# A change to a kernel

A Trainium2 kernel in raw Bass. Each change is traced through the code before it is run; then its result is given, and at the end why.

## The inputs

From the reference program:

~~~python
D_MODEL = 1024
BATCH = 1
SEQ = 1024
DEPTH = 1
DEC_BATCH = 1
DEC_SEQ = 2048
PAST_LEN = 128
N_META = 16
GRID_W = 64
Q_BLOCK = 128
ROPE_THETA = 10000.0
NORM_EPS = 1e-6
GQA_HEADS = 8
GQA_KV_HEADS = 2
GQA_HEAD_DIM = 64
GQA_WIDTH = GQA_HEADS * GQA_HEAD_DIM
MLA_HEADS = 8
MLA_Q_RANK = 256
MLA_KV_RANK = 128
MLA_NOPE_DIM = 64
MLA_ROPE_DIM = 32
MLA_V_DIM = 64
MLA_QK_DIM = MLA_NOPE_DIM + MLA_ROPE_DIM
MLA_WIDTH = MLA_HEADS * MLA_V_DIM
D_MIX = GQA_WIDTH + MLA_WIDTH
IN_SPLITS = (GQA_HEADS * GQA_HEAD_DIM,
             GQA_KV_HEADS * GQA_HEAD_DIM,
             GQA_KV_HEADS * GQA_HEAD_DIM,
             MLA_Q_RANK,
             MLA_KV_RANK,
             MLA_ROPE_DIM)
D_IN = 512 + 128 + 128 + 256 + 128 + 32
IN_SPLIT_POINTS = (512, 640, 768, 1024, 1152)
N_GROUPS = 4
EXPERTS_PER_GROUP = 8
N_EXPERTS = N_GROUPS * EXPERTS_PER_GROUP
TOP_K = 2
D_EXPERT = 256
MOE_BLOCK = 128
kernel_name = "hymba_gqa_mla_hier_moe_encoder"
~~~

The reference program's inputs, by name, type and shape:

~~~text
x_prompt: float32 [1, 1024, 1024]
x_sample: float32 [1, 2048, 1024]
meta_tokens: float32 [16, 1024]
norm_mix_g: float32 [1, 1024]
w_in: float32 [1, 1024, 1184]
gqa_q_norm_g: float32 [1, 64]
gqa_k_norm_g: float32 [1, 64]
mla_q_norm_g: float32 [1, 256]
mla_kv_norm_g: float32 [1, 128]
w_mla_q_up: float32 [1, 256, 768]
w_mla_kv_up: float32 [1, 128, 1024]
gqa_out_norm_g: float32 [1, 512]
mla_out_norm_g: float32 [1, 512]
w_out: float32 [1, 1024, 1024]
norm_ffn_g: float32 [1, 1024]
w_router_group: float32 [1, 1024, 4]
b_router_group: float32 [1, 4]
w_router_expert: float32 [1, 1024, 32]
b_router_expert: float32 [1, 32]
w_expert_gate: float32 [1, 32, 1024, 256]
w_expert_up: float32 [1, 32, 1024, 256]
w_expert_down: float32 [1, 32, 256, 1024]
norm_final_g: float32 [1024]
~~~

## The kernel

This version passes the check below. Parts that the changes do not touch are left out, as marked.

~~~python
import numpy as np
import concourse.bass as bass
from concourse import mybir
from contextlib import ExitStack
F32 = mybir.dt.float32
F32R = mybir.dt.float32r
I32 = mybir.dt.int32
U32 = mybir.dt.uint32
ALU = mybir.AluOpType
ACT = mybir.ActivationFunctionType
AX = mybir.AxisListType
P = 128
D = 1024
KC = D // P
SEQ, DEC_SEQ, META = 1024, 2048, 16
TOK = SEQ + DEC_SEQ
KEYS = TOK + META
TILES = TOK // P
SUP = 4
W = SUP * P
EPS = 1e-6
GH, GKV, GD = 8, 2, 64
MH, QR, KVR, ND, RD, VD = 8, 256, 128, 64, 32, 64
# ... lines 24 to 31 left out
PAIRS = GH // 2
NV = PAIRS + MH
VC = 2 * VD
# ... lines 35 to 40 left out
def stage_project(nc, t):
# ... lines 42 to 45 left out
    with ExitStack() as ctx:
        def sb(name, shape, dt=F32):
            return ctx.enter_context(nc.sbuf_tensor("a_" + name, shape, dt))
        def ps(name, shape):
            return ctx.enter_context(nc.psum_tensor("a_" + name, shape, F32))
        def sem(name):
            return ctx.enter_context(nc.semaphore("a_" + name))
        w_hi = sb("w_hi", [P, KC, D_PAD], F32R)
        w_lo = sb("w_lo", [P, KC, D_PAD], F32R)
# ... lines 55 to 57 left out
        ident = sb("ident", [P, P])
# ... lines 59 to 88 left out
        vst_g = sb("vst_g", [P, 2, BT, PAIRS, VC])
        vst_m = sb("vst_m", [P, BT, MH, VC])
# ... lines 91 to 103 left out
        w_raw = stage[:, 0:KC * D_PAD].rearrange("p (c n) -> p c n", c=KC)
# ... lines 105 to 108 left out
        w_loaded = [sem(f"w_loaded{c}") for c in range(KC // 2)]
# ... lines 110 to 112 left out
        w_rounded, w_rest = sem("w_rounded"), sem("w_rest")
# ... lines 114 to 130 left out
        def count(units, kinds):
            return sum(kind in kinds for kind, _ in units)
# ... lines 133 to 154 left out
        def _(sp):
            def load_x(T):
                sp.dma_start(x[:, :], t["xall"][bass.ds(T * P, P), :]).then_inc(x_loaded, 16)
# ... lines 158 to 254 left out
            def body(g, first, last):
                for k in range(4):
# ... lines 257 to 266 left out
                    if k % 2 == 1:
                        B = batch_of(g, k, first)
# ... lines 269 to 284 left out
        def _(pool):
            def v_copy(T, s, b, j):
                pool.wait_ge(z_ready, 3 * T + 2)
# ... lines 288 to 298 stand in the diff
            def body(g, first, last):
# ... lines 300 to 309 left out
        def _(act):
# ... lines 311 to 345 left out
            def mla_out(B):
                units = FIRST if B is None else FULL
                wait_stored_m(act, B)
                for u, (kind, j) in enumerate(units):
# ... lines 350 to 355 left out
                    if kind == "n":
                        nc.scalar.activation(qn_hi[:, pair, :].bitcast(F32R), two, ACT.Copy, scale=MSCALE).then_inc(mla_a, 1)
                    elif kind == "k" and B is None:
                        nc.scalar.activation(mk_hi[:, pair, P:P + META].bitcast(F32R), two[:, :, 0:META], ACT.Copy).then_inc(mla_a, 1)
                    elif kind == "k":
# ... lines 361 to 367 stand in the diff
            x_stats(0, 0)
            act.wait_ge(setup, 16 * 6)
            for c in range(KC):
                act.wait_ge(w_loaded[c // 2], 16)
                nc.scalar.activation(w_hi[:, c, :], w_raw[:, c, :], ACT.Copy, scale=g_mix[:, c:c + 1]).then_inc(w_rounded, 1)
# ... lines 373 to 398 left out
        def _(dve):
# ... lines 400 to 459 left out
            def mla_out(B):
# ... lines 461 to 465 left out
                for u, (kind, j) in enumerate(units):
# ... lines 467 to 472 left out
                    two = psX[:, u % 2, :].rearrange("p (a n) -> p a n", a=2)
# ... lines 474 to 482 stand in the diff
                        i = nc.vector.tensor_tensor(mk_lo[:, pair, c].bitcast(F32R), src, mk_hi[:, pair, c], ALU.subtract)
# ... lines 484 to 515 left out
            def body(g, first, last):
                for k in range(4):
# ... lines 518 to 521 left out
                    if k % 2 == 1:
                        B = batch_of(g, k, first)
# ... lines 524 to 538 left out
        def _(pe):
# ... lines 540 to 595 left out
            def body(g, first, last):
                for k in range(4):
# ... lines 598 to 600 left out
                    if k % 2 == 1:
                        mla(batch_of(g, k, first), T - 2)
                    tr(T - 1, 1 - s, some_before=not (first and k == 0))
# ... lines 604 to 610 stand in the diff
        def ps(name, shape):
            return ctx.enter_context(nc.psum_tensor("b_" + name, shape, F32))
        def sem(name):
            return ctx.enter_context(nc.semaphore("b_" + name))
        PROMPT, SAMPLE, META_S = META, META + SEQ, META + TOK
        KT = KCOLS
        q0 = [sb(f"q0_{s}", [P, TOK], F32R) for s in range(2)]
# ... lines 618 to 639 stand in the diff
        mx_s = sb("mx_s", [P, DEC_SEQ // P, len(CUT_S)])
        mx_p = sb("mx_p", [P, SEQ // P, len(CUT_P)])
# ... lines 642 to 648 stand in the diff
        ident_loaded = sem("ident_loaded")
# ... lines 650 to 652 left out
        ld_p = [sem("prompt_loaded0"), sem("prompt_loaded1")]
# ... lines 654 to 659 stand in the diff
        ot_ready = sem("ot_ready")
        t_psum = sem("t_psum")
        t_free = sem("t_free")
        o_ready = sem("o_ready")
        o_stored = [sem("o_stored0"), sem("o_stored1")]
        m_psum = sem("m_psum")
# ... lines 666 to 672 stand in the diff
        ITEMS = []
        BLOCKS_END = []
# ... lines 675 to 681 left out
        NI = len(ITEMS)
        NB = len(BLOCKS_END)
        END_OF = {j: b for b, (j, _) in enumerate(BLOCKS_END)}
# ... lines 685 to 687 left out
        for first, tiles, at, cuts in ((SEQ // P, DEC_SEQ // P, SAMPLE, CUT_S), (0, SEQ // P, 0, CUT_P)):
            for i in range(tiles):
# ... lines 690 to 701 stand in the diff
        HEADS = GH + MH
        def loads_seen(i, gqa, part):
# ... lines 704 to 707 left out
        def slot_of(s, j):
            return (s * NI + j) % NP
        def reuse(s, j):
            back = 2 * NI % NP
            return back if s == 0 and j < back else NP
# ... lines 713 to 734 left out
        def _(sp):
            def load(h, i, s, gqa, part):
# ... lines 737 to 740 left out
                def dma(dst, src):
                    sp.dma_start(dst.bitcast(F32), src).then_inc(sm, 16)
# ... lines 743 to 751 left out
                else:
# ... lines 753 to 760 left out
                    dma(k1[s][0:ND, k], t["KML"][rk, k])
                    dma(k1[s][ND:QKD, k], t["KRL"][:, k])
# ... lines 763 to 779 stand in the diff
            sp.wait_ge(cleared, 1)
            for s in range(2):
# ... lines 782 to 787 stand in the diff
                more = not isinstance(h, int) or h + 2 < HEADS
                kind = gqa if not isinstance(h, int) else h + 2 < GH
                if more:
                    sp.wait_ge(pv_done, h * NI + SAMPLE_LAST + 1 + NP)
                    load(h + 2, i + 1, s, kind, "s")
                row(h + 1, 1 - s, nxt)
                if more:
                    sp.wait_ge(pv_done, h * NI + NI + NP)
                    sp.sem_inc(carrier, 1)
                    load(h + 2, i + 1, s, kind, "p")
                o_store(sp, h, NB - 1)
# ... lines 799 to 806 stand in the diff
                nc.gpsimd.tensor_tensor(p_lo[:, slot, :], prob[:, slot, :], p_hi[:, slot, :].bitcast(F32),
                                        ALU.subtract).then_inc(lo_ready, 1)
# ... lines 809 to 849 stand in the diff
                act.wait_ge(o_stored[b], 16 * (HEADS * NB // 2 + 1))
# ... lines 851 to 875 stand in the diff
                nc.vector.tensor_reduce(nmx[:, 0:SEQ // P], mx_p[:, :, :], AX.X, ALU.max, negate=True)
# ... lines 877 to 912 stand in the diff
            nc.vector.tensor_tensor(pair_id[:, :], ident[:, 0:VD], ident[:, VD:2 * VD], ALU.add)
# ... lines 914 to 931 stand in the diff
                        if j == FINISH_AT:
                            finish(h + 1)
                        if j == ROW_AT:
# ... lines 935 to 945 stand in the diff
        def _(pe):
            def qk(h, s, gqa, j):
                qc, kc, kn, _, _, _ = ITEMS[j]
                pe.wait_ge(p_ready, h * NI + j + 1)
                q, k = slice(qc, qc + W), slice(kc, kc + kn)
                passes = ([(k0, q0, P), (k1, q1, GD + 1)] if gqa else
                          [(k0, q0, QKD + 1), (k0, q1, QKD), (k1, q0, QKD)])
                for n, (kk, qq, r) in enumerate(passes):
# ... lines 954 to 1007 stand in the diff
            for u in range(NU):
# ... lines 1009 to 1012 left out
            pe.wait_ge(row_loaded, 16)
# ... lines 1014 to 1022 stand in the diff
                if UNITS[u][0] == 0 and UNITS[u][3] == 0:
                    pe.wait_ge(ld_p[1 - s], loads_seen(i1, nxt, "p"))
                unit(h + 1, 1 - s, nxt, u)
            def head(h, i, s, gqa, nxt, last):
                i1 = i + s
                for j in range(R, NI):
                    qk(h, s, gqa, j)
                    units = () if last else UNIT_AT.get(j, ())
                    for u in units[:1]:
# ... lines 1032 to 1041 stand in the diff
                    pe.wait_ge(row_loaded, 16 * h + 32)
                for j in range(R):
# ... lines 1044 to 1059 stand in the diff
        def ps(name, shape):
            return ctx.enter_context(nc.psum_tensor("c_" + name, shape, F32))
        def sem(name):
# ... lines 1063 to 1076 stand in the diff
        junk = sb("junk", [P, D])
# ... lines 1078 to 1081 left out
        oT = sb("oT", [P, KC, P])
        oT_hi = sb("oT_hi", [P, 2, KC, P], F32R)
        oT_lo = sb("oT_lo", [P, 2, KC, P], F32R)
# ... lines 1085 to 1092 left out
        psY = ps("psY", [P, 2, 512])
# ... lines 1094 to 1100 stand in the diff
        x_loaded = [sem("x_loaded0"), sem("x_loaded1")]
        ostd_ready, orr_ready, os_ready = sem("ostd_ready"), sem("orr_ready"), sem("os_ready")
        oT_psum, oT_ready, hi_ready, lo_ready = sem("oT_psum"), sem("oT_ready"), sem("hi_ready"), sem("lo_ready")
# ... lines 1104 to 1107 left out
        N = TILES
# ... lines 1109 to 1119 left out
        def at_least(T, n):
            return not isinstance(T, int) or T >= n
# ... lines 1122 to 1124 left out
        def _(sp):
            def load_o(T, s):
# ... lines 1127 to 1143 stand in the diff
            def store(T, j, s):
# ... lines 1145 to 1161 left out
        def _(act):
# ... lines 1163 to 1181 left out
            def h_stats(T, s):
                act.drain()
                act.wait_ge(h2_ready, T + 1)
                nc.scalar.activation(junk[:, :], h2[:, s, :], ACT.Square, accum_out=hss[:, s:s + 1])
# ... lines 1186 to 1199 stand in the diff
                if below(T, N - 1):
# ... lines 1201 to 1206 left out
        def _(dve):
# ... lines 1208 to 1219 left out
            def h_out(T, j, s):
# ... lines 1221 to 1223 left out
                    dve.wait_ge(h_stored[s], 32 * j)
# ... lines 1225 to 1230 stand in the diff
                nc.vector.scalar_tensor_tensor(u2[:, s, :], h2[:, s, :], hr[:, s:s + 1], g_ffn[:, :],
                                               ALU.mult, ALU.mult).then_inc(u2_ready, 1)
            def uT_out(T):
                dve.wait_ge(uT_psum, T + 1)
                nc.vector.tensor_copy(uT[:, :, :], psU[:, :, :].rearrange("p b (c n) -> p (b c) n", n=P)).then_inc(uT_ready, 1)
            def lg_out(T):
                dve.wait_ge(r_psum, T + 1)
                nc.vector.tensor_scalar(lg[0:NR, :], psR[:, 0:P], b_r[:, 0:1], None, ALU.add).then_inc(lg_ready, 1)
# ... lines 1239 to 1257 stand in the diff
                if at_least(T, 2):
# ... lines 1259 to 1263 left out
                if below(T, N - 1):
# ... lines 1265 to 1281 stand in the diff
        @block.tensor
        def _(pe):
# ... lines 1284 to 1291 left out
            def y_of(T, s):
# ... lines 1293 to 1305 stand in the diff
                if at_least(T, 1):
                    pe.wait_ge(uT_ready, T)
                uv = u2[:, s, :].rearrange("p (m c) -> p c m", c=KC)
                for c in range(KC):
# ... lines 1310 to 1315 stand in the diff
                for c in range(KC):
                    i = nc.tensor.matmul(psR[:, 0:P], w_r[:, c, :], uT[:, c, :], start=c == 0, stop=c == KC - 1)
                i.then_inc(r_psum, 1)
            def l_turn(T):
                pe.wait_ge(lg_ready, T + 1)
# ... lines 1321 to 1345 stand in the diff
def stage_route(nc, t, logits, eb, idx, gates):
    with ExitStack() as ctx:
        def sb(name, shape, dt=F32):
            return ctx.enter_context(nc.sbuf_tensor("r_" + name, shape, dt))
        def sem(name):
            return ctx.enter_context(nc.semaphore("r_" + name))
        NR = G + E
        N = TILES
        HN = N // 2
# ... lines 1355 to 1358 left out
        cols = sb("cols", [P, P])
# ... lines 1360 to 1378 left out
        den = sb("den", [P, N])
# ... lines 1380 to 1383 left out
        before = sb("before", [P, N + 1, E])
# ... lines 1385 to 1407 left out
        psT = ctx.enter_context(nc.psum_tensor("r_psT", [P, 2, 512], F32))
# ... lines 1409 to 1573 left out
def stage_experts(nc, t, eb, idx, gates):
    with ExitStack() as ctx:
        def sb(name, shape, dt=F32):
            return ctx.enter_context(nc.sbuf_tensor("e_" + name, shape, dt))
        def ps(name, shape):
            return ctx.enter_context(nc.psum_tensor("e_" + name, shape, F32))
        def sem(name):
            return ctx.enter_context(nc.semaphore("e_" + name))
        HC = DE // P
        HK = KC // 2
        ident = sb("ident", [P, P])
# ... lines 1585 to 1602 left out
        w_loaded, w_ready = sem("w_loaded"), sem("w_ready")
# ... lines 1604 to 1820 left out
def stage_combine(nc, t):
    with ExitStack() as ctx:
        def sb(name, shape, dt=F32):
            return ctx.enter_context(nc.sbuf_tensor("f_" + name, shape, dt))
        def sem(name):
            return ctx.enter_context(nc.semaphore("f_" + name))
        N = TILES
# ... lines 1828 to 1879 left out
def hymba_trunk(nc, t):
# ... lines 1881 to 1893 stand in the diff
def layouts(i):
# ... lines 1895 to 1897 left out
    rows = lambda a: np.broadcast_to(a, (P,) + a.shape)
# ... lines 1899 to 1964 left out
~~~

## The check

Each version is built for the chip and then run in the instruction-level simulator with its race detector on. The run must end, and the outputs must be finite and agree with the reference within bounds. A version can fail by a data race, a semaphore race, a deadlock, NaN or inf, wrong values, a read of memory that it has not written, or a refusal by the build. The simulator fills memory that was never written with NaN and refuses most reads of bytes that still belong to an earlier tile. The race detector takes semaphore waits and drains, with what follows from them, as order. Queue order serves between TensorE's matmuls and transposes, except in the row-tile case below; on another engine it does not order a compute instruction's write after an earlier compute instruction's read, whatever the distance. It also counts as data races, when nothing orders them, two engines on one PSUM bank and 32-partition quadrant, reads included; two matmuls from different row tiles of one tiling mode into one bank and quadrant; and two Pool instructions in which different Q7 cores both read or both write the same 16 partitions, the cores being counted from each operand's start partition. A wait on an engine's compute instruction covers its earlier compute instructions. Most reads of SBUF or PSUM bytes last written under another tensor's name are refused, padding included.

## Change 1, to the kernel above

~~~diff
--- before.py
+++ after.py
@@ -288,11 +288,11 @@
                 pool.sem_inc(pool_carrier, 1)
                 src = z[:, s, ZV:ZCQ].rearrange("p (h c) -> p h c", c=VD)
                 for copy in range(2):
-                    nc.gpsimd.tensor_copy(vst_g[:, b, j, copy:PAIRS:2, 0:VD].bitcast(F32R), src)
+                    nc.gpsimd.tensor_copy(vst_g[:, b, j, copy:PAIRS:2, VD:VC].bitcast(F32R), src)
                 pool.drain()
                 for copy in range(2):
-                    i = nc.gpsimd.tensor_tensor(vst_g[:, b, j, copy:PAIRS:2, VD:VC].bitcast(F32R), src,
-                                                vst_g[:, b, j, copy:PAIRS:2, 0:VD], ALU.subtract)
+                    i = nc.gpsimd.tensor_tensor(vst_g[:, b, j, copy:PAIRS:2, 0:VD].bitcast(F32R), src,
+                                                vst_g[:, b, j, copy:PAIRS:2, VD:VC], ALU.subtract)
                 i.then_inc(v_copied, 1)
             pool.sem_inc(stored_t[0], 16)
             v_copy(0, 0, 1, 1)
@@ -361,7 +361,7 @@
                         nc.scalar.activation(mk_hi[:, pair, :].bitcast(F32R), two, ACT.Copy).then_inc(mla_a, 1)
                     else:
                         r = META if B is None else P
-                        nc.scalar.activation(vst_m[0:r, j, :, 0:VD].bitcast(F32R),
+                        nc.scalar.activation(vst_m[0:r, j, :, VD:VC].bitcast(F32R),
                                              bank[0:r, :].rearrange("p (h c) -> p h c", c=VD), ACT.Copy).then_inc(mla_a, 1)
             act.wait_ge(consts, 1)
             xt_round(0, 0)
@@ -474,9 +474,9 @@
                     pair = slice(2 * j, 2 * j + 2)
                     if kind == "v":
                         r = META if B is None else P
-                        i = nc.vector.tensor_tensor(vst_m[0:r, j, :, VD:VC].bitcast(F32R),
+                        i = nc.vector.tensor_tensor(vst_m[0:r, j, :, 0:VD].bitcast(F32R),
                                                     psX[0:r, u % 2, :].rearrange("p (h c) -> p h c", c=VD),
-                                                    vst_m[0:r, j, :, 0:VD], ALU.subtract)
+                                                    vst_m[0:r, j, :, VD:VC], ALU.subtract)
                     elif kind == "k":
                         c = slice(P, P + META) if B is None else slice(0, BW)
                         src = two[:, :, 0:META] if B is None else two
@@ -604,7 +604,7 @@
             rounds(pe, body)
             tr(LAST, LAST % 2)
             mla(2 * ROUNDS - 1, LAST)
-def stage_attend(nc, t):
+def stage_attend(nc, t, mix, mix_loaded):
     with ExitStack() as ctx:
         def sb(name, shape, dt=F32):
             return ctx.enter_context(nc.sbuf_tensor("b_" + name, shape, dt))
@@ -618,22 +618,22 @@
         q1 = [sb(f"q1_{s}", [P, TOK], F32R) for s in range(2)]
         k0 = [sb(f"k0_{s}", [P, KT], F32R) for s in range(2)]
         k1 = [sb(f"k1_{s}", [P, KT], F32R) for s in range(2)]
-        v = [sb(f"v_{s}", [P, TILES, VC], F32R) for s in range(2)]
-        v_meta = [sb(f"v_meta_{s}", [P, VC], F32R) for s in range(2)]
+        v = [sb(f"v_{s}", [P, TILES, VC + 1], F32R) for s in range(2)]
+        v_meta = [sb(f"v_meta_{s}", [P, VC + 1], F32R) for s in range(2)]
+        REST, ROUNDED, BOTH = slice(0, VD), slice(VD, VC + 1), slice(0, VC)
         M_HI, M_LO = slice(0, META), slice(32, 32 + META)
         ident = sb("ident", [P, P])
         pair_id = sb("pair_id", [P, VD])
         ones = sb("ones", [P, 1])
         zeros = sb("zeros", [P, 256])
         NP = 6
+        MB = 2
         prob = sb("prob", [P, NP, W])
         p_hi = sb("p_hi", [P, NP, W], F32R)
         p_lo = sb("p_lo", [P, NP, W], F32R)
         oT = sb("oT", [P, 2, W])
         accS = sb("accS", [P, 2, W])
-        den = sb("den", [P, SUP])
         rden = sb("rden", [P, SUP])
-        o_lo = sb("o_lo", [P, SUP, VD])
         ost = sb("ost", [P, 2, SUP, VD])
         CUT_S, CUT_P = [414, 414, 412, 412, 412], [348, 346, 346]
         assert sum(CUT_S) == META + DEC_SEQ and sum(CUT_P) == META + SEQ
@@ -642,7 +642,7 @@
         nmx = sb("nmx", [P, TILES])
         nmxT = sb("nmxT", [TILES, P], F32R)
         psS = ps("psS", [P, 2, W])
-        psM = ps("psM", [P, 2, 512])
+        psM = ps("psM", [P, MB, 512])
         acc = ps("acc", [P, W])
         psO = ps("psO", [P, 2, W])
         psT = ps("psT", [P, 512])
@@ -654,6 +654,7 @@
         s_psum = sem("s_psum")
         p_ready = sem("p_ready")
         lo_ready = sem("lo_ready")
+        lo_ready_dve = sem("lo_ready_dve")
         den_done = sem("den_done")
         meta_lo_ready = sem("meta_lo_ready")
         pv_done = sem("pv_done")
@@ -666,7 +667,6 @@
         m_free = sem("m_free")
         nmx_ready = sem("nmx_ready")
         row_made = sem("row_made")
-        row_kept = sem("row_kept")
         row_loaded = sem("row_loaded")
         pool_carrier = sem("pool_carrier")
         carrier = sem("carrier")
@@ -690,12 +690,18 @@
                 UNITS += [(first + i, at + sum(cuts[:u]), cuts[u], u) for u in range(len(cuts))]
         NU = len(UNITS)
         R = 6
-        HI_LAG, LO_LAG, DEN_LAG = 2, 4, 3
-        SPAN = 68
+        HI_LAG, LO_LAG, SPLIT_LAG, DEN_LAG = 2, 4, 2, 3
+        SPAN = 70
         UNIT_AT = {}
+        calm = [j for j in range(R, R + SPAN) if j - 7 not in END_OF and ITEMS[j - DEN_LAG][2] != META]
         for u in range(NU):
-            UNIT_AT.setdefault(R + u * SPAN // NU, []).append(u)
+            UNIT_AT.setdefault(calm[u * len(calm) // NU], []).append(u)
         FINISH_AT, ROW_AT = R + SPAN, R + SPAN + 3
+        META_ITEM = [kn == META for _, _, kn, _, _, _ in ITEMS]
+        NKEY = META_ITEM.count(False)
+        def rest_of(h, j, gqa):
+            n = META_ITEM[:j].count(False) + 1
+            return (lo_ready_dve, h * NKEY + n) if gqa else (lo_ready, (h - GH) * NKEY + n)
         NUSE = NB + 1
         ROW_USE = sum(j + 6 < ROW_AT for j, _ in BLOCKS_END)
         assert all(j + 7 != ROW_AT for j, _ in BLOCKS_END)
@@ -763,17 +769,15 @@
                     vh = m + PAIRS
                 vcol = bass.ds(vh * VC, VC)
                 if part == "s":
-                    dma(v[s][:, SEQ // P:TILES, :], t["V"][META + SEQ:KEYS, vcol].rearrange("(c p) d -> p c d", p=P))
+                    dma(v[s][:, SEQ // P:TILES, BOTH], t["V"][META + SEQ:KEYS, vcol].rearrange("(c p) d -> p c d", p=P))
                 else:
-                    dma(v[s][:, 0:SEQ // P, :], t["V"][META:META + SEQ, vcol].rearrange("(c p) d -> p c d", p=P))
+                    dma(v[s][:, 0:SEQ // P, BOTH], t["V"][META:META + SEQ, vcol].rearrange("(c p) d -> p c d", p=P))
                     for rows in (M_HI, M_LO):
-                        dma(v_meta[s][rows, :], t["V"][0:META, vcol])
+                        dma(v_meta[s][rows, BOTH], t["V"][0:META, vcol])
             def row(n, s, gqa):
                 sp.wait_ge(row_made, n + 1)
-                sp.dma_start(t["MX"].rearrange("(a b) -> a b", b=P), nmxT[:, :].bitcast(F32)).then_inc(row_kept, 16)
-                sp.wait_ge(row_kept, 16 * n + 32)
                 dst = q1[s][GD:GD + 1, :] if gqa else q0[s][QKD:QKD + 1, :]
-                sp.dma_start(dst.bitcast(F32), t["MX"].rearrange("(a b) -> a b", a=1)).then_inc(row_loaded, 16)
+                sp.dma_start(dst.bitcast(F32).rearrange("o (a b) -> o a b", b=P), nmxT[:, :].bitcast(F32)).then_inc(row_loaded, 16)
                 sp.wait_ge(row_loaded, 16 * n + 16)
                 sp.sem_inc(carrier, 1)
             sp.dma_start(ident[:, :], t["ident"]).then_inc(ident_loaded, 16)
@@ -782,6 +786,9 @@
                 load(s, 0, s, True, "s")
                 load(s, 0, s, True, "p")
             row(0, 0, True)
+            for name in MIX_PARTS:
+                src = t["w_out"].rearrange("(p c) n -> p c n", c=KC)[:, 0:KC // 2, :] if name == "w_out" else t[name]
+                sp.dma_start(mix[name], src).then_inc(mix_loaded, 16)
             def head(h, i, s, gqa, nxt, last):
                 if last:
                     return
@@ -799,8 +806,8 @@
             over_heads(sp, head)
         @block.gpsimd
         def _(pool):
-            def remainder(h, s, j):
-                if ITEMS[j][2] == META:
+            def remainder(h, s, gqa, j):
+                if gqa or META_ITEM[j]:
                     return
                 slot = slot_of(s, j)
                 pool.wait_ge(p_ready, h * NI + j + 3)
@@ -809,41 +816,43 @@
             pool.wait_ge(cleared, 1)
             def head(h, i, s, gqa, nxt, last):
                 for j in range(NI):
-                    remainder(h, s, j)
+                    remainder(h, s, gqa, j)
             over_heads(pool, head)
         @block.scalar
         def _(act):
-            def exp(h, s, j):
+            def exp(h, s, gqa, j):
                 _, _, kn, _, _, _ = ITEMS[j]
                 act.wait_ge(s_psum, h * NI + j + 1)
                 act.wait_ge(pv_done, h * NI + j + 1 + NP - reuse(s, j))
-                act.wait_ge(den_done, h * NI + j + 1 + NP - reuse(s, j))
+                if not gqa:
+                    act.wait_ge(den_done, (h - GH) * NI + j + 1 + NP - reuse(s, j))
                 slot = slot_of(s, j)
                 nc.scalar.activation(p_hi[0:kn, slot, :], psS[0:kn, j % 2, :], ACT.Exp)
                 nc.scalar.activation(prob[0:kn, slot, :], psS[0:kn, j % 2, :], ACT.Exp).then_inc(p_ready, 1)
-            def o_out(h, b):
+            def o_out(h, b, gqa):
+                r = VD + 1 if gqa else P
                 act.wait_ge(pv_done, h * NI + BLOCKS_END[b][0] + 1 + NP)
-                nc.scalar.activation(oT[:, b % 2, :], psO[:, b % 2, :], ACT.Copy).then_inc(ot_ready, 1)
+                nc.scalar.activation(oT[0:r, b % 2, :], psO[0:r, b % 2, :], ACT.Copy).then_inc(ot_ready, 1)
             act.sem_inc(pv_done, NP)
             act.wait_ge(cleared, 1)
             for j in range(R):
-                exp(0, 0, j)
+                exp(0, 0, True, j)
             for c in range(D // 256):
                 for name in ("U2", "H2"):
                     act.dma_start(t[name][0:P, c * 256:c * 256 + 256], zeros[:, :]).then_inc(cleared_rows, 16)
             def head(h, i, s, gqa, nxt, last):
                 for j in range(R, NI):
-                    exp(h, s, j)
+                    exp(h, s, gqa, j)
                     if j - 5 in END_OF:
-                        o_out(h, END_OF[j - 5])
+                        o_out(h, END_OF[j - 5], gqa)
                     if j - 9 in END_OF:
                         o_store(act, h, END_OF[j - 9])
                 if not last:
                     for j in range(R - 1):
-                        exp(h + 1, 1 - s, j)
-                o_out(h, NB - 1)
+                        exp(h + 1, 1 - s, nxt, j)
+                o_out(h, NB - 1, gqa)
                 if not last:
-                    exp(h + 1, 1 - s, R - 1)
+                    exp(h + 1, 1 - s, nxt, R - 1)
             over_heads(act, head)
             o_store(act, HEADS - 1, NB - 1)
             for b in range(2):
@@ -851,25 +860,43 @@
             act.wait_ge(cleared_rows, 2 * 16 * (D // 256))
         @block.vector
         def _(dve):
+            def meta_rest(h, s, j):
+                slot = slot_of(s, j)
+                nc.vector.tensor_tensor(p_hi[M_LO, slot, :], prob[M_HI, slot, :], p_hi[M_HI, slot, :].bitcast(F32),
+                                        ALU.subtract).then_inc(meta_lo_ready, 1)
+            def split(h, s, j):
+                dve.wait_ge(p_ready, h * NI + j + 3)
+                if META_ITEM[j]:
+                    meta_rest(h, s, j)
+                    return
+                slot = slot_of(s, j)
+                nc.vector.tensor_tensor(p_lo[:, slot, :], prob[:, slot, :], p_hi[:, slot, :].bitcast(F32),
+                                        ALU.subtract).then_inc(lo_ready_dve, 1)
             def den_add(h, s, j):
                 _, _, kn, _, first, last = ITEMS[j]
                 slot = slot_of(s, j)
                 dve.wait_ge(p_ready, h * NI + j + 3)
-                if kn == META:
-                    nc.vector.tensor_tensor(p_hi[M_LO, slot, :], prob[0:kn, slot, :], p_hi[0:kn, slot, :].bitcast(F32),
-                                            ALU.subtract).then_inc(meta_lo_ready, 1)
-                dve.wait_ge(den_done, h * NI + j + NP)
+                if META_ITEM[j]:
+                    meta_rest(h, s, j)
+                dve.wait_ge(den_done, (h - GH) * NI + j + NP)
                 if first:
                     m = nc.vector.tensor_copy(acc[:, :], prob[:, slot, :])
                 else:
                     out = accS[:, BLOCK_OF[j] % 2, :] if last else acc[0:kn, :]
                     m = nc.vector.tensor_tensor(out, acc[0:kn, :], prob[0:kn, slot, :], ALU.add)
                 m.then_inc(den_done, 1)
+            def follow(h, s, gqa, j):
+                if gqa:
+                    split(h, s, j)
+                else:
+                    den_add(h, s, j)
+            def lag(gqa):
+                return SPLIT_LAG if gqa else DEN_LAG
             def unit(n, u):
                 q, _, n_keys, g = UNITS[u]
                 dve.wait_ge(m_psum, n * NU + u + 1)
                 dst = mx_s[:, q - SEQ // P, g:g + 1] if q >= SEQ // P else mx_p[:, q, g:g + 1]
-                nc.vector.tensor_reduce(dst, psM[:, u % 2, 0:n_keys], AX.X, ALU.max).then_inc(m_free, 1)
+                nc.vector.tensor_reduce(dst, psM[:, u % MB, 0:n_keys], AX.X, ALU.max).then_inc(m_free, 1)
             def finish(n):
                 dve.drain()
                 nc.vector.tensor_reduce(nmx[:, SEQ // P:], mx_s[:, :, :], AX.X, ALU.max, negate=True)
@@ -877,36 +904,28 @@
                 dve.drain().then_inc(nmx_ready, 1)
             def row(n, u):
                 dve.wait_ge(t_psum, u + 1)
-                dve.wait_ge(row_kept, 16 * n + 16)
+                if not isinstance(n, int) or n > 0:
+                    dve.wait_ge(row_loaded, 16 * n)
                 nc.vector.tensor_copy(nmxT[:, :], psT[0:TILES, 0:P])
                 dve.drain().then_inc(row_made, 1)
                 dve.drain().then_inc(t_free, 1)
             def normalise(h, b, u, gqa):
                 dve.drain()
                 dve.wait_ge(t_psum, u + 1)
-                stored = 16 * (h * (NB // 2) + b // 2 + 1)
-                rr = rden[:, :].unsqueeze(2).broadcast_to([P, SUP, VD])
                 if gqa:
+                    tv = psT[:, 0:SUP * (VD + 1)].rearrange("p (j c) -> p j c", c=VD + 1)
+                    den = tv[:, :, VD:VD + 1]
+                else:
                     tv = psT[:, 0:SUP * VD].rearrange("p (j c) -> p j c", c=VD)
-                    nc.vector.reciprocal(rden[:, :], psT[:, SUP * VD:SUP * VD + SUP])
-                    dve.drain()
-                    dve.wait_ge(o_stored[b % 2], stored)
-                    nc.vector.tensor_tensor(ost[:, b % 2, :, :], tv, rr, ALU.mult).then_inc(o_ready, 1)
-                    dve.drain().then_inc(t_free, 1)
-                    return
-                tv = psO[:, b % 2, :].rearrange("p (j c) -> p j c", c=P)
-                nc.vector.tensor_reduce(den[:, :], psT[:, :].rearrange("p (j c) -> p j c", c=P), AX.X, ALU.add)
+                    den = psT[:, SUP * VD:SUP * VD + SUP].unsqueeze(2)
+                nc.vector.reciprocal(rden[:, :].unsqueeze(2), den)
                 dve.drain()
-                nc.vector.reciprocal(rden[:, :], den[:, :])
+                dve.wait_ge(o_stored[b % 2], 16 * (h * (NB // 2) + b // 2 + 1))
+                nc.vector.tensor_tensor(ost[:, b % 2, :, :], tv[:, :, 0:VD],
+                                        rden[:, :].unsqueeze(2).broadcast_to([P, SUP, VD]), ALU.mult).then_inc(o_ready, 1)
                 dve.drain().then_inc(t_free, 1)
-                dve.wait_ge(o_stored[b % 2], stored)
-                nc.vector.tensor_tensor(o_lo[:, :, :], tv[:, :, VD:2 * VD], rr, ALU.mult)
-                nc.vector.tensor_tensor(ost[:, b % 2, :, :], tv[:, :, 0:VD], rr, ALU.mult)
-                dve.drain()
-                nc.vector.tensor_tensor(ost[:, b % 2, :, :], ost[:, b % 2, :, :], o_lo[:, :, :], ALU.add).then_inc(o_ready, 1)
             for b in range(2):
                 dve.sem_inc(o_stored[b], 16)
-            dve.sem_inc(row_kept, 16)
             nc.vector.memset(zeros[:, :], 0.0)
             nc.vector.memset(ones[:, :], 1.0)
             dve.wait_ge(ident_loaded, 16)
@@ -914,18 +933,22 @@
             nc.vector.memset(p_hi[:, :, :].bitcast(F32), 0.0)
             nc.vector.memset(p_lo[:, :, :].bitcast(F32), 0.0)
             for s in range(2):
-                nc.vector.memset(v_meta[s][:, :].bitcast(F32), 0.0)
+                nc.vector.memset(v_meta[s][:, BOTH].bitcast(F32), 0.0)
+                nc.vector.memset(v_meta[s][:, VC:VC + 1].bitcast(F32), 0.0)
+                for rows in (M_HI, M_LO):
+                    nc.vector.memset(v_meta[s][rows, VC:VC + 1].bitcast(F32), 1.0)
+                nc.vector.memset(v[s][:, :, VC:VC + 1].bitcast(F32), 1.0)
             dve.drain().then_inc(cleared, 1)
             for u in range(NU):
                 unit(0, u)
             finish(0)
             row(0, 0)
             dve.sem_inc(den_done, NP)
-            for j in range(R - DEN_LAG):
-                den_add(0, 0, j)
+            for j in range(R - SPLIT_LAG):
+                split(0, 0, j)
             def head(h, i, s, gqa, nxt, last):
                 for j in range(R, NI):
-                    den_add(h, s, j - DEN_LAG)
+                    follow(h, s, gqa, j - lag(gqa))
                     if not last:
                         for u in UNIT_AT.get(j, ()):
                             unit(h + 1, u)
@@ -935,11 +958,11 @@
                             row(h + 1, h * NUSE + 1 + ROW_USE)
                     if j - 7 in END_OF:
                         normalise(h, END_OF[j - 7], use(h, END_OF[j - 7], last), gqa)
-                for j in range(DEN_LAG):
-                    den_add(h, s, NI - DEN_LAG + j)
+                for j in range(NI - lag(gqa), NI):
+                    follow(h, s, gqa, j)
                 if not last:
-                    for j in range(R - DEN_LAG):
-                        den_add(h + 1, 1 - s, j)
+                    for j in range(R - lag(nxt)):
+                        follow(h + 1, 1 - s, nxt, j)
                 normalise(h, NB - 1, use(h, NB - 1, last), gqa)
             over_heads(dve, head)
         @block.tensor
@@ -954,54 +977,68 @@
                     m = nc.tensor.matmul(psS[0:kn, j % 2, :], kk[s][0:r, k], qq[s][0:r, q],
                                          start=n == 0, stop=n == len(passes) - 1)
                 m.then_inc(s_psum, 1)
-            def pv_hi(h, s, j):
+            def pv_hi(h, s, gqa, j):
                 _, _, kn, vc, first, _ = ITEMS[j]
                 b = BLOCK_OF[j]
                 if kn == META:
                     return
                 pe.wait_ge(p_ready, h * NI + j + 3)
                 if first:
-                    pe.wait_ge(o_ready, h * NB + b + 1)
-                nc.tensor.matmul(psO[:, b % 2, :], v[s][:, vc, :], p_hi[:, slot_of(s, j), :], start=first, stop=False)
-            def pv_lo(h, s, j):
+                    pe.wait_ge(ot_ready, h * NB + b + 1)
+                p = p_hi[:, slot_of(s, j), :]
+                if gqa:
+                    nc.tensor.matmul(psO[0:VD + 1, b % 2, :], v[s][:, vc, ROUNDED], p, start=first, stop=False)
+                    nc.tensor.matmul(psO[0:VD, b % 2, :], v[s][:, vc, REST], p, start=False, stop=False)
+                else:
+                    nc.tensor.matmul(psO[:, b % 2, :], v[s][:, vc, BOTH], p, start=first, stop=False)
+            def pv_lo(h, s, gqa, j):
                 _, _, kn, vc, _, last = ITEMS[j]
                 b = BLOCK_OF[j]
                 if kn == META:
+                    pe.wait_ge(p_ready, h * NI + j + 3)
                     pe.wait_ge(meta_lo_ready, h * NB + b + 1)
-                    nc.tensor.matmul(psO[:, b % 2, :], v_meta[s][0:48, :], p_hi[0:48, slot_of(s, j), :],
-                                     start=False, stop=False).then_inc(pv_done, 1)
+                    slot = slot_of(s, j)
+                    if gqa:
+                        nc.tensor.matmul(psO[0:VD, b % 2, :], v_meta[s][M_HI, REST], p_hi[M_HI, slot, :], start=False, stop=False)
+                        i = nc.tensor.matmul(psO[0:VD + 1, b % 2, :], v_meta[s][0:48, ROUNDED], p_hi[0:48, slot, :],
+                                             start=False, stop=False)
+                    else:
+                        i = nc.tensor.matmul(psO[:, b % 2, :], v_meta[s][0:48, BOTH], p_hi[0:48, slot, :], start=False, stop=False)
+                    i.then_inc(pv_done, 1)
                     return
-                metas = sum(k < j for k in range(NI) if ITEMS[k][2] == META)
-                pe.wait_ge(lo_ready, h * (NI - NB) + j - metas + 1)
-                nc.tensor.matmul(psO[:, b % 2, :], v[s][:, vc, :], p_lo[:, slot_of(s, j), :],
+                ready, n = rest_of(h, j, gqa)
+                pe.wait_ge(ready, n)
+                r, cols = (VD + 1, ROUNDED) if gqa else (P, BOTH)
+                nc.tensor.matmul(psO[0:r, b % 2, :], v[s][:, vc, cols], p_lo[:, slot_of(s, j), :],
                                  start=False, stop=last).then_inc(pv_done, 1)
             def unit(n, s, gqa, u):
                 q, kc, kn, _ = UNITS[u]
                 pe.wait_ge(m_free, n * NU + u + 1)
                 r = P if gqa else QKD
-                nc.tensor.matmul(psM[:, u % 2, 0:kn], q0[s][0:r, q * P:q * P + P], k0[s][0:r, kc:kc + kn],
+                nc.tensor.matmul(psM[:, u % MB, 0:kn], q0[s][0:r, q * P:q * P + P], k0[s][0:r, kc:kc + kn],
                                  start=True, stop=True).then_inc(m_psum, 1)
             def row(n, u):
                 pe.wait_ge(nmx_ready, n + 1)
                 pe.wait_ge(t_free, u + 1)
                 nc.tensor.transpose(psT[0:TILES, 0:P], nmx[:, :], ident[:, :]).then_inc(t_psum, 1)
             def o_turn(h, b, u, gqa):
-                pe.wait_ge(ot_ready, h * NB + b + 1)
+                pe.wait_ge(ot_ready, h * NB + b + 3)
                 pe.wait_ge(t_free, u + 1)
-                pe.wait_ge(den_done, h * NI + BLOCKS_END[b][0] + 1 + NP)
+                if not gqa:
+                    pe.wait_ge(den_done, (h - GH) * NI + BLOCKS_END[b][0] + 1 + NP)
                 for c in range(SUP):
                     cc = slice(c * P, c * P + P)
                     if gqa:
+                        m = nc.tensor.transpose(psT[:, c * (VD + 1):(c + 1) * (VD + 1)], oT[0:VD + 1, b % 2, cc], ident[0:VD + 1, 0:VD + 1])
+                    else:
                         nc.tensor.matmul(psT[:, c * VD:c * VD + VD], oT[:, b % 2, cc], pair_id[:, :], start=True, stop=True)
                         m = nc.tensor.matmul(psT[:, SUP * VD + c:SUP * VD + c + 1], accS[:, b % 2, cc], ones[:, :],
                                              start=True, stop=True)
-                        continue
-                    nc.tensor.transpose(psO[:, b % 2, cc], oT[:, b % 2, cc], ident[:, :])
-                    m = nc.tensor.transpose(psT[:, cc], accS[:, b % 2, cc], ident[:, :])
                 m.then_inc(t_psum, 1)
             pe.sem_inc(p_ready, 2)
             pe.sem_inc(o_ready, 2)
-            pe.sem_inc(m_free, 2)
+            pe.sem_inc(m_free, MB)
+            pe.sem_inc(ot_ready, 2)
             pe.sem_inc(t_free, 1)
             pe.wait_ge(ident_loaded, 16)
             pe.wait_ge(ld_s[0], loads_seen(0, True, "s"))
@@ -1014,9 +1051,9 @@
             for j in range(R):
                 qk(0, 0, True, j)
                 if j >= HI_LAG:
-                    pv_hi(0, 0, j - HI_LAG)
+                    pv_hi(0, 0, True, j - HI_LAG)
                 if j >= LO_LAG:
-                    pv_lo(0, 0, j - LO_LAG)
+                    pv_lo(0, 0, True, j - LO_LAG)
             def unit_of(h, i1, s, nxt, u):
                 if u == 0:
                     pe.wait_ge(ld_s[1 - s], loads_seen(i1, nxt, "s"))
@@ -1032,10 +1069,10 @@
                         unit_of(h, i1, s, nxt, u)
                     if not last and j == ROW_AT:
                         row(h + 1, h * NUSE + 1 + ROW_USE)
-                    pv_hi(h, s, j - HI_LAG)
+                    pv_hi(h, s, gqa, j - HI_LAG)
                     for u in units[1:]:
                         unit_of(h, i1, s, nxt, u)
-                    pv_lo(h, s, j - LO_LAG)
+                    pv_lo(h, s, gqa, j - LO_LAG)
                     if j - 6 in END_OF:
                         o_turn(h, END_OF[j - 6], use(h, END_OF[j - 6], last), gqa)
                 if not last:
@@ -1044,16 +1081,18 @@
                     if not last:
                         qk(h + 1, 1 - s, nxt, j)
                     if j < HI_LAG:
-                        pv_hi(h, s, NI - HI_LAG + j)
+                        pv_hi(h, s, gqa, NI - HI_LAG + j)
                     elif not last:
-                        pv_hi(h + 1, 1 - s, j - HI_LAG)
+                        pv_hi(h + 1, 1 - s, nxt, j - HI_LAG)
                     if j < LO_LAG:
-                        pv_lo(h, s, NI - LO_LAG + j)
+                        pv_lo(h, s, gqa, NI - LO_LAG + j)
                     elif not last:
-                        pv_lo(h + 1, 1 - s, j - LO_LAG)
+                        pv_lo(h + 1, 1 - s, nxt, j - LO_LAG)
                 o_turn(h, NB - 1, use(h, NB - 1, last), gqa)
             over_heads(pe, head)
-def stage_mix_out(nc, t, logits):
+MIX_PARTS = ("w_out", "g_out", "ident")
+MIX_SHAPES = ([P, KC // 2, D], [P, KC], [P, P])
+def stage_mix_out(nc, t, logits, mix, mix_loaded):
     with ExitStack() as ctx:
         def sb(name, shape, dt=F32):
             return ctx.enter_context(nc.sbuf_tensor("c_" + name, shape, dt))
@@ -1063,14 +1102,14 @@
             return ctx.enter_context(nc.semaphore("c_" + name))
         NR = G + E
         H = D // 2
-        w_raw = sb("w_raw", [P, KC, D])
+        w_first, g_out, ident = [mix[name] for name in MIX_PARTS]
+        w_second = sb("w_second", [P, KC // 2, D])
+        w_raw = [(w_first, w_second)[c // (KC // 2)][:, c % (KC // 2), :] for c in range(KC)]
         w_hi = sb("w_hi", [P, KC, D], F32R)
         w_lo = sb("w_lo", [P, KC, D], F32R)
         w_r = sb("w_r", [P, KC, NR])
         b_r = sb("b_r", [NR, 1])
-        g_out = sb("g_out", [P, KC])
         g_ffn = sb("g_ffn", [P, D])
-        ident = sb("ident", [P, P])
         eps = sb("eps", [P, 1])
         o = sb("o", [P, 2, D])
         x = sb("x", [P, 2, D])
@@ -1094,7 +1133,7 @@
         psU = ps("psU", [P, 2, 512])
         psR = ps("psR", [NR, 512])
         psL = ps("psL", [P, 512])
-        w_loaded, small_loaded = [sem("w_loaded0"), sem("w_loaded1")], sem("small_loaded")
+        small_loaded, second_loaded = sem("small_loaded"), sem("second_loaded")
         w_hi_ready, w_lo_ready = sem("w_hi_ready"), sem("w_lo_ready")
         eps_ready = sem("eps_ready")
         o_loaded = [sem("o_loaded0"), sem("o_loaded1")]
@@ -1127,17 +1166,13 @@
                 sp.dma_start(o[:, s, :], t["O"][bass.ds(T * P, P), :]).then_inc(o_loaded[s], 16)
             def load_x(T, s):
                 sp.dma_start(x[:, s, :], t["xall"][bass.ds(T * P + P, P), :]).then_inc(x_loaded[s], 16)
-            sp.dma_start(ident[:, :], t["ident"]).then_inc(small_loaded, 16)
-            sp.dma_start(g_out[:, :], t["g_out"]).then_inc(small_loaded, 16)
+            load_o(0, 0)
+            load_o(1, 1)
+            sp.dma_start(w_second[:, :, :], t["w_out"].rearrange("(p c) n -> p c n", c=KC)[:, KC // 2:KC, :]).then_inc(second_loaded, 16)
+            load_x(0, 0)
             sp.dma_start(w_r[:, :, :], t["w_r"].rearrange("(p c) n -> p c n", c=KC)).then_inc(small_loaded, 16)
             sp.dma_start(b_r[:, :], t["b_r"]).then_inc(small_loaded, 16)
             sp.dma_start(g_ffn[:, :], t["g_ffn"]).then_inc(small_loaded, 16)
-            load_o(0, 0)
-            load_o(1, 1)
-            for part in range(2):
-                c = slice(part * KC // 2, (part + 1) * KC // 2)
-                sp.dma_start(w_raw[:, c, :], t["w_out"].rearrange("(p c) n -> p c n", c=KC)[:, c, :]).then_inc(w_loaded[part], 16)
-            load_x(0, 0)
             load_x(1, 1)
             sp.wait_ge(os_ready, 1)
             load_o(2, 0)
@@ -1186,14 +1221,19 @@
                 act.drain()
                 nc.scalar.activation(hstd[:, s:s + 1], hss[:, s:s + 1], ACT.Sqrt, scale=1.0 / D,
                                      bias=eps[:, 0:1]).then_inc(hstd_ready, 1)
+            def w_round(c):
+                if c == KC // 2:
+                    act.wait_ge(second_loaded, 16)
+                nc.scalar.activation(w_hi[:, c, :], w_raw[c], ACT.Copy).then_inc(w_hi_ready, 1)
+            act.wait_ge(mix_loaded, 16 * len(MIX_PARTS))
+            for c in range(2):
+                w_round(c)
             act.wait_ge(eps_ready, 1)
             o_scaled(0, 0, 0, again=False)
             o_scaled(1, 0, 1, again=False)
-            for part in range(2):
-                c = slice(part * KC // 2, (part + 1) * KC // 2)
-                act.wait_ge(w_loaded[part], 16)
-                nc.scalar.activation(w_hi[:, c, :], w_raw[:, c, :], ACT.Copy).then_inc(w_hi_ready, 1)
             oT_rounded(0, 0)
+            for c in range(2, KC):
+                w_round(c)
             def body(T, j, s):
                 if at_least(T, 1):
                     h_stats(T - 1, 1 - s)
@@ -1225,6 +1265,8 @@
                 nc.vector.tensor_tensor(h2[:, s, :], psY[:, :, :].rearrange("p b n -> p (b n)"), x[:, s, :],
                                         ALU.add).then_inc(h2_ready, 1)
             def u_out(T, s):
+                if isinstance(T, int) and T == 0:
+                    dve.wait_ge(small_loaded, 16 * 3)
                 dve.wait_ge(hstd_ready, T + 1)
                 nc.vector.reciprocal(hr[:, s:s + 1], hstd[:, s:s + 1])
                 dve.drain()
@@ -1239,19 +1281,22 @@
             def l_out(T):
                 dve.wait_ge(l_psum, T + 1)
                 nc.vector.tensor_copy(logits[:, bass.ds(T * NR, NR)], psL[:, 0:NR]).then_inc(l_ready, 1)
+            def w_rest(c):
+                dve.wait_ge(w_hi_ready, c + 1)
+                nc.vector.tensor_tensor(w_lo[:, c, :], w_raw[c], w_hi[:, c, :].bitcast(F32),
+                                        ALU.subtract).then_inc(w_lo_ready, 1)
             nc.vector.memset(lg[:, :], 0.0)
             nc.vector.memset(eps[:, :], EPS).then_inc(eps_ready, 1)
             dve.drain()
-            dve.wait_ge(small_loaded, 16 * 5)
+            dve.wait_ge(mix_loaded, 16 * len(MIX_PARTS))
+            for c in range(2):
+                w_rest(c)
             o_recip(0, 0)
             o_recip(1, 1)
-            for part in range(2):
-                c = slice(part * KC // 2, (part + 1) * KC // 2)
-                dve.wait_ge(w_hi_ready, part + 1)
-                nc.vector.tensor_tensor(w_lo[:, c, :], w_raw[:, c, :], w_hi[:, c, :].bitcast(F32),
-                                        ALU.subtract).then_inc(w_lo_ready, 1)
             oT_out(0)
             oT_rest(0, 0)
+            for c in range(2, KC):
+                w_rest(c)
             def body(T, j, s):
                 if at_least(T, 1):
                     h_out(T - 1, j - 1 if s == 0 else j, 1 - s)
@@ -1265,17 +1310,19 @@
                     oT_rest(T + 1, 1 - s)
                 if below(T, N - 2):
                     o_recip(T + 2, s)
+                if at_least(T, 4):
+                    l_out(T - 4)
                 if at_least(T, 3):
-                    l_out(T - 3)
-                if at_least(T, 2):
-                    lg_out(T - 2)
+                    lg_out(T - 3)
             over_tiles(dve, body)
             h_out(N - 1, N // 2 - 1, 1)
             uT_out(N - 2)
             u_out(N - 1, 1)
+            l_out(N - 4)
+            lg_out(N - 3)
+            uT_out(N - 1)
             l_out(N - 3)
             lg_out(N - 2)
-            uT_out(N - 1)
             l_out(N - 2)
             lg_out(N - 1)
             l_out(N - 1)
@@ -1293,13 +1340,13 @@
                 pe.wait_ge(lo_ready, T + 1)
                 if at_least(T, 1):
                     pe.wait_ge(h2_ready, T)
-                for b in range(2):
-                    n = 0
-                    for c in range(KC):
-                        for a, w in ((oT_hi, w_hi), (oT_lo, w_hi), (oT_hi, w_lo)):
+                for c in range(KC):
+                    if isinstance(T, int) and T == 0:
+                        pe.wait_ge(w_lo_ready, c + 1)
+                    for k, (a, w) in enumerate(((oT_hi, w_hi), (oT_lo, w_hi), (oT_hi, w_lo))):
+                        for b in range(2):
                             i = nc.tensor.matmul(psY[:, b, :], a[:, s, c, :], w[:, c, b * 512:b * 512 + 512],
-                                                 start=n == 0, stop=n == 3 * KC - 1)
-                            n += 1
+                                                 start=c == 0 and k == 0, stop=c == KC - 1 and k == 2)
                 i.then_inc(y_psum, 1)
             def u_turn(T, s):
                 pe.wait_ge(u2_ready, T + 1)
@@ -1310,6 +1357,8 @@
                     i = nc.tensor.transpose(psU[:, c // 4, (c % 4) * P:(c % 4) * P + P], uv[:, c, :], ident[:, :])
                 i.then_inc(uT_psum, 1)
             def route(T):
+                if isinstance(T, int) and T == 0:
+                    pe.wait_ge(small_loaded, 16 * 3)
                 pe.wait_ge(uT_ready, T + 1)
                 if at_least(T, 1):
                     pe.wait_ge(lg_ready, T)
@@ -1321,25 +1370,26 @@
                 if at_least(T, 1):
                     pe.wait_ge(l_ready, T)
                 nc.tensor.transpose(psL[:, 0:P], lg[:, :], ident[:, :]).then_inc(l_psum, 1)
-            pe.wait_ge(small_loaded, 16 * 5)
+            pe.wait_ge(mix_loaded, 16 * len(MIX_PARTS))
             o_turn(0, 0, first=True)
             o_turn(1, 1)
-            pe.wait_ge(w_lo_ready, 2)
             def body(T, j, s):
-                if at_least(T, 3):
-                    l_turn(T - 3)
+                if at_least(T, 4):
+                    l_turn(T - 4)
                 y_of(T, s)
+                if at_least(T, 2):
+                    route(T - 2)
                 if at_least(T, 1):
                     u_turn(T - 1, 1 - s)
                 if below(T, N - 2):
                     o_turn(T + 2, s)
-                if at_least(T, 1):
-                    route(T - 1)
             over_tiles(pe, body)
+            l_turn(N - 4)
+            route(N - 2)
+            u_turn(N - 1, 1)
             l_turn(N - 3)
-            u_turn(N - 1, 1)
+            route(N - 1)
             l_turn(N - 2)
-            route(N - 1)
             l_turn(N - 1)
 EXPERT_AT, NEW_AT, TARGET_AT, SLOT_AT, PAIRS_AT, STORED_AT, ADDED_AT = [k * BLOCKS for k in range(5)] + [4 * BLOCKS + 1, 4 * BLOCKS + 2]
 WS = 4
@@ -1881,13 +1931,17 @@
     for name, (shape, dt) in SCRATCH.items():
         t[name] = nc.dram_tensor(name, shape, dt).ap()
     stage_project(nc, t)
-    stage_attend(nc, t)
     with ExitStack() as ctx:
         logits = ctx.enter_context(nc.sbuf_tensor("logits", [P, TILES * (G + E)], F32))
         gates = ctx.enter_context(nc.sbuf_tensor("gates", [P, BLOCKS], F32))
         eb = ctx.enter_context(nc.sbuf_tensor("eb", [1, 4 * BLOCKS + 3], I32))
         idx = ctx.enter_context(nc.sbuf_tensor("idx", [P, BLOCKS], I32))
-        stage_mix_out(nc, t, logits)
+        with ExitStack() as inner:
+            mix = {n: inner.enter_context(nc.sbuf_tensor("c_" + n, shape, F32))[tuple(slice(None) for _ in shape)]
+                   for n, shape in zip(MIX_PARTS, MIX_SHAPES)}
+            mix_loaded = inner.enter_context(nc.semaphore("mix_loaded"))
+            stage_attend(nc, t, mix, mix_loaded)
+            stage_mix_out(nc, t, logits, mix, mix_loaded)
         stage_route(nc, t, logits, eb, idx, gates)
         stage_experts(nc, t, eb, idx, gates)
         stage_combine(nc, t)
~~~

### Trace

**Step 1. Hunks in order.**
- Project: `vst_g` and `vst_m` swap halves, rounded V to `VD:VC` and rest to `0:VD`, on Pool, ACT and DVE.
- Attend allocation: `v`, `v_meta` gain column 128. `den`, `o_lo`, `row_kept` go. `lo_ready_dve`, `REST`, `ROUNDED`, `BOTH`, `MB` arrive.
- Schedule: `SPAN` 70, `calm`, `SPLIT_LAG`, `rest_of`.
- SP: V loads take `BOTH`; `row` copies `nmxT` straight to q1/q0; `mix` loads are added.
- Pool: remainder for MLA heads only. ACT: `den_done` wait for MLA only; `o_out` copies 65 rows for GQA.
- DVE: `meta_rest`, `split`, `follow`, new `normalise`, column memsets.
- PE: 65-row PV, `ot_ready` guards psO, new `o_turn`.
- mix_out: weights split into `mix` and `w_second`, rounded per chunk, logits pipeline one tile later.
- Trunk: `logits`, `gates`, `eb`, `idx` and `mix` now live through attend.

**Step 2. V halves.** Pool writes `VD:VC`, drains, and then subtracts into `0:VD`. ACT writes `vst_m` hi and DVE reads that same half. MLA multiplies `BOTH` and folds with `pair_id`, `ident[:, 0:VD] + ident[:, VD:2*VD]`, which is symmetric in the halves. The swap agrees everywhere.

**Step 3. GQA product.** The first key tile writes `psO[0:65]` with `start=first`; per the Trainium skill's PSUM page this clears the bank over the written quadrants, 0 to 95. `REST` then adds to rows 0 to 63. `p_lo` times `ROUNDED` adds the third product. Row 64 is ones·(p_hi+p_lo), the denominator. Meta: `REST` with K=16, then `ROUNDED` over 48 rows, with ones in 0–15 and 32–47. Rows 16–31 of `v_meta` are zero and `p_hi` there is finite, from the memset or an earlier `exp`. The K=16 and K=48 matmuls both start at row 0 and have different tile sizes, so they are not different row tiles of one mode.

Is column 128 ever lost? Loads name `[..., BOTH]`, so the ones survive. PE first reads them after `p_ready`, which follows ACT's wait on `cleared`, which follows the memsets.

**Step 4. The memsets of column 128.** `memset(v_meta[s][:, VC:VC + 1], 0.0)` is followed on DVE by 1.0 into the same rows with no drain between. Is that a race? The check says that queue order outside TensorE does not order a write after an earlier read; this is a write after a write by one engine. The Trainium skill does not say that DVE writes land out of order. Some risk remains and no printed line settles it.

**Step 5. Slots.** Per head NI = 4·17 + 2·9 = 86, NB = 6, NKEY = 80, and `back` = 172 % 6 = 4. GQA `exp` no longer waits for DVE reads of `prob`. `split` raises `lo_ready_dve` and `meta_rest` raises `meta_lo_ready`; `pv_lo` waits for those before raising `pv_done`, which `exp` awaits. That closes the reuse.

At h=8, j=0 the den wait is 0+1+6−4 = 3, met by the initial 6; j=6 asks for 7, the first den item. At h=10, j=0 it asks 172+1+2 = 175, item 168, slot 0's previous user. `lo_ready` restarts at h−8 = 0, matching a Pool that skips GQA.

DVE lag handover: the head end runs `NI - lag(gqa)` to NI, then `R - lag(nxt)` items of the next head; the next body resumes at `R - lag`. No item is repeated or missed at 7→8.

**Step 6. psO and oT.** For global block n, `pv_hi` waits `ot_ready` ≥ n+1 with 2 preset, so the copy-out of n−2 is done before its bank is cleared. `o_turn` waits n+3, which is copy n. Can `o_out(n)` overwrite `oT` before `o_turn(n-2)` reads it? It waits `pv_done` at block n's end, and PE issued that matmul after `o_turn(n-2)`; a wait on an engine's compute instruction covers its earlier compute instructions. For n−2 = 5, `o_turn` follows the next head's item 5, while block 1 ends at item 33. `accS` is guarded by `normalise`'s `t_psum` wait.

**Step 7. normalise.** GQA transposes place four [128,65] results in 260 columns of psT, within 512. The denominator view is [P,4,1], as is `rden.unsqueeze(2)`. Each DVE instruction takes one PSUM tensor. A drain separates the reciprocal from its reader, and `t_free` follows a drain.

**Step 8. Stalls in attend.** Block ends are 16, 33, 50, 67, 76, 85. At END+7 DVE normalises with no unit, since `calm` excludes those steps. PE reaches `o_turn` at END+6, needing `ot_ready`, which ACT gives after `exp(END+5)`. `FINISH_AT` is 76, after every unit step; `ROW_AT` is 79, and no END+7 equals 79. With 104 units over `calm`, one or two fall on a step, and PE and DVE visit them in the same order.

**Step 9. Row copy.** `nmxT` is [24,128] and the destination view is [1,24,128]: 3072 elements in the same order, partition dim first and one partition long, with a contiguous run inside it, so DMA's dim-0 rule holds. Whether the builder wants equal ranks is not shown. Reuse of `nmxT`: DVE waits `row_loaded` ≥ 16·n, and head n−1's copy raises exactly that.

**Step 10. Space.** Attend, in bytes: q 49152, k about 49400, v 24768, `v_meta` 1032, probabilities 36864, oT and accS 8192, the rest near 5000; roughly 174 KB. `mix` adds 16928 and `logits` with small ones about 5400, giving near 197 KB of about 213 KB. KCOLS is left out, but the margin is wide.

**Step 11. mix_out startup.** The three mix DMAs make 48, and PE, ACT and DVE each wait for it. Chunk 4 waits `second_loaded`. `y_of(0)` waits `w_lo_ready` c+1, and DVE got there through `w_hi_ready` c+1. `w_r` is behind `small_loaded` in `route(0)`; `g_ffn` and `b_r` are behind it in `u_out(0)`. Banks b=0,1 interleave, each starting once at c=0, k=0.

**Step 12. Late logits.** Body T on PE: l(T−4), y(T), route(T−2), u(T−1). `route(T-2)` needs `lg_out(T-3)`, at the end of DVE body T, whose inputs are `route(T-3)` and l(T−4), both issued earlier. `uT` reuse: `u_turn(T-1)` now follows `route(T-2)`, so `uT_psum` covers that read. `lg` is rewritten after `l_out(T-4)`. The tail finishes l N−4..N−1 and route N−2, N−1 without a cycle. `at_least(T, 4)` needs the looped T to begin at 4 or more; `over_tiles` is left out. The old T−3 use with paired slots already suggests a start of 4.

**Step 13. Forecast.** The riskiest new access is `oT`/`psO` without `o_ready`; it is closed by `pe.wait_ge(ot_ready, h * NB + b + 1)` and by the PE order behind `pv_done`. What remains is the undrained zero-then-one memset (a race, if counted) and the row copy's rank (a refusal, if counted). Neither is supported by a stated rule, so a pass is expected.

Verdict before the run: it passes the check (chance of passing: 71 in 100).

### Result

The version failed with a data race.

~~~text
RaceCondition: Single-core race (core 0)
WRITE(b_v_meta_0) without proper synchronization with prior op WRITE(b_v_meta_0) which is DVE instruction #877, but this WRITE is only synchronized with DVE instructions through #870.
Prior Instruction I-9490 : DVE Memset out=[dt.float32@b_v_meta_0_set+128:[[129, 128], [1, 1]]] mode=Const constant=0 
Current Instruction I-9491 : DVE Memset out=[dt.float32@b_v_meta_0_set+128:[[129, 16], [1, 1]]] mode=Const constant=1065353216 
~~~

## Trying a fix

Step 4 found this fault. Instruction I-9490 is its 0.0 memset over 128 partitions of `b_v_meta_0`, and I-9491 its 1.0 memset over rows 0 to 15; coverage stops at DVE #870, before #877. A drain between them supplies the order in both passes over `s`.

~~~diff
--- before.py
+++ after.py
@@ -936,4 +936,5 @@
                 nc.vector.memset(v_meta[s][:, BOTH].bitcast(F32), 0.0)
                 nc.vector.memset(v_meta[s][:, VC:VC + 1].bitcast(F32), 0.0)
+                dve.drain()
                 for rows in (M_HI, M_LO):
                     nc.vector.memset(v_meta[s][rows, VC:VC + 1].bitcast(F32), 1.0)
~~~

The drain completes the zero memset before either group of ones is written, for both `v_meta` tensors. The two groups touch disjoint rows, and the `BOTH` memset touches other columns. No semaphore count or space total changes. The remaining risk is a later fault hidden by this early stop, such as the row copy, the column-128 operands or the shifted logits turns; their printed waits appear to close. Chance of passing: 85 in 100.

The patched version passed the check.

The run confirms that one drain per `s` orders the zero before the ones, and no second fault shows; the patched version was not run on a chip. It cures the fault: the drain adds real order, ahead of both `M_HI` and `M_LO`. It keeps every part of the change.

## Why change 1 failed

The deciding rule comes from the stated check together with the message: waits and drains count as order, and queue order on DVE does not, here for a write after a write. Before the change each `v_meta[s]` was filled by one memset in this set-up, so no second DVE write overlapped the first.

Whether a chip would be harmed is unclear. The Trainium skill's VectorE page has the next op wait until the pipe empties, adds that an op that is not held starts earlier, and measures same-engine read-after-write as unsafe without a semaphore. The pair here is a write after a write, and its outcome does not follow from a measurement of a read after a write. If the zero landed last, the GQA denominators would lose the meta keys.

The trace in hindsight. Step 4 found the exact pair and then set it aside: "no printed line settles it". It read the check's sentence as covering only a write after an earlier read, and leaned on the skill instead. But that sentence and the one before it decide together: the detector "takes semaphore waits and drains, with what follows from them, as order", and the next sentence grants queue order only between TensorE instructions. Two overlapping DVE writes with neither between them are unordered. Step 13 repeated the error for the memset with "Neither is supported by a stated rule".

The second doubt, the row copy's rank, is in the patched version too and was accepted.

Step 10's limit and sums are both in decimal kB, since 208 KiB is 212,992 bytes. Step 2's symmetry holds because `pair_id` is the sum of two half blocks of the identity.

To carry over. When two instructions of one engine other than TensorE write the same bytes, such as a fill and then an overlapping fill, look for a drain or a wait that orders them; this detector reported a race for two consecutive DVE writes that had neither between them.
